# A change to a kernel

A Trainium2 kernel in raw Bass. Each change is traced through the code before it is run; then its result is given, and at the end why.

## The inputs

From the reference program:

~~~python
D_MODEL = 1024
BATCH = 1
SEQ = 256
DEPTH = 1
GRID_W = 64
CTX_LEN = 256
CHUNK = 128
RET_HEADS = 4
RET_DK = 128
RET_DV = 128
ML_HEADS = 4
ML_DH = 128
RET_W = RET_HEADS * RET_DK
RET_VW = RET_HEADS * RET_DV
ML_W = ML_HEADS * ML_DH
N_ML_GATES = 4 * ML_HEADS
FFN_HIDDEN = -((-8 * D_MODEL) // (3 * 256)) * 256
ROPE_BASE = 10000.0
EPS = 1e-6
IN_WIDTHS = (RET_W, RET_W, RET_VW, RET_VW, ML_W, ML_W, ML_W, ML_W, N_ML_GATES, D_MODEL, D_MODEL)
IN_COLS = sum(IN_WIDTHS)
DEPTH_2 = 2
NORM_EPS = 1e-6
NEG_INF = -1e30
A_HEADS = 8
A_KV_HEADS = 2
A_HEAD_DIM = 64
WINDOW = 128
A_BLOCK = 128
B_WIDTH = 512
B_GROUPS = 4
B_CHUNK = 128
C_HEADS = 8
C_Q_LORA = 384
C_KV_LORA = 256
C_NOPE = 64
C_ROPE = 32
C_V = 64
C_BLOCK = 128
D_WIDTH = 512
D_CONV = 3
N_EXPERTS = 16
EXPERT_FF = 1024
EC_FACTOR = 2
A_Q_W = A_HEADS * A_HEAD_DIM
A_KV_W = A_KV_HEADS * A_HEAD_DIM
EVEN_CTX_COLS = 2 * A_KV_W
EVEN_IN = EVEN_CTX_COLS + A_Q_W + 2 * B_WIDTH
EVEN_OUT = A_Q_W + B_WIDTH
def setup_inputs(seed=0):
    out = dict(first_inputs(seed))
    for name, value in second_inputs(seed + 1).items():
        if name != "x":
            out[name + "_2"] = value
    return out
def setup_inputs(seed=0):
    import zlib
    import numpy as np
    out = dict(_drawn_inputs(seed))
    spreads = {}
    factors = {'norm1_gain': 4.389,
     'norm2_gain': 7.098,
     'mod_b_2': 3.621,
     'norm2_g_2': 3.657,
     'ev_sink_2': 8.0,
     'ev_sgu_norm_g_2': 5.561,
     'ev_sgu_b_2': 2.891,
     'od_q_norm_g_2': 8.0,
     'od_w_uq_2': 2.916,
     'od_kv_norm_g_2': 8.0}
    for name, (base, spread) in spreads.items():
        noise = np.random.default_rng([zlib.crc32(name.encode()), seed]).standard_normal(out[name].shape)
        drawn = base * np.exp(spread * noise) if base else spread * noise
        out[name] = jnp.asarray(drawn.astype(out[name].dtype))
    for name, factor in factors.items():
        out[name] = (out[name] * factor).astype(out[name].dtype)
    return out
~~~

## The kernel

This version passes the check below. Parts that the changes do not touch are left out, as marked.

~~~python
from contextlib import ExitStack
import concourse.bass as bass
import numpy as np
from concourse import mybir
F32 = mybir.dt.float32
ACT = mybir.ActivationFunctionType
ALU = mybir.AluOpType
AX = mybir.AxisListType.X
P = 128
D = 1024
KD = D // P
N = 256
# ... lines 13 to 17 left out
EARLY, SLOTS = 6, 7
# ... lines 19 to 26 left out
C_ID, C_LE, C_GE, C_ONE, C_SWAP, C_SEL, C_IOTA, C_PICK, C_RT, C_END = 0, 128, 256, 384, 512, 640, 644, 676, 680, 714
# ... lines 28 to 100 left out
def weight_blocks(w):
# ... lines 102 to 141 left out
    eo = np.concatenate([w["ev_w_out_2"][0][pairs], w["ev_w_out_2"][0][512:]])
# ... lines 143 to 166 left out
    last = out[1, E - 1, 5].reshape(P, 4, 4, FF // 4)
# ... lines 168 to 211 left out
    def new(self, job, late=False):
        assert job not in self.place, job
        if late:
            b, self.next_late = self.next_late, 4 + (self.next_late - 3) % 4
        else:
            b, self.next_bank = self.next_bank, (self.next_bank + 1) % 8
        self.turns[b] += 1
        self.place[job] = (b, self.turns[b])
        return self.turns[b]
    def at(self, job):
        return self.place[job]
    def bank(self, job):
        return self.banks[:, self.at(job)[0], :]
    def is_free(self, job):
        b, turn = self.at(job)
        return self.drained[b], turn - 1
    def fills(self, job):
        return self.filled[self.at(job)[0]], 1
    def is_filled(self, job):
        b, turn = self.at(job)
        return self.filled[b], turn
    def is_drained(self, job):
        b, turn = self.at(job)
        return self.drained[b], turn
class Lane:
    def __init__(self, jobs, own, flag):
        self.jobs, self.own, self.flag = jobs, own, flag
        self.n, self.raised, self.last = 0, {}, None
    def steps(self):
        self.n += 1
        self.last = (self.own, self.n)
        return self.own, 1
    def raises(self, name):
        self.raised[name] = self.raised.get(name, 0) + 1
        self.last = (self.flag(name), self.raised[name])
        return self.flag(name), 1
    def frees(self, job):
        self.last = self.jobs.is_drained(job)
        return self.last[0], 1
def two_blocks(nc, t, widths, out):
    with ExitStack() as ctx:
        def sb(name, cols):
            return ctx.enter_context(nc.sbuf_tensor(name, [P, cols], F32))
        semaphores = {}
        def flag(name):
            if name not in semaphores:
                semaphores[name] = ctx.enter_context(nc.semaphore(name))
            return semaphores[name]
        ring = ctx.enter_context(nc.sbuf_tensor("ring", [P, SLOTS, 4096], F32))
        arena = sb("arena", 16384)
        xT = ctx.enter_context(nc.sbuf_tensor("xT", [P, KD, N], F32))
        cT = ctx.enter_context(nc.sbuf_tensor("cT", [P, KD, N], F32))
        hT = ctx.enter_context(nc.sbuf_tensor("hT", [P, 2, KD, N], F32))
# ... lines 265 to 267 left out
        mod = ctx.enter_context(nc.sbuf_tensor("mod", [P, 3, 48, 2], F32))
# ... lines 269 to 275 left out
        router_w = ctx.enter_context(nc.sbuf_tensor("router_w", [P, KD, 32], F32))
        banks = ctx.enter_context(nc.psum_tensor("banks", [P, 8, 512], F32))
        def carve(at, *shape):
            n = int(np.prod(shape))
            assert at + n <= 16384, (at, shape)
            v = arena[:, at:at + n]
            if len(shape) == 1:
                return v
            names = "abcd"[:len(shape)]
            return v.rearrange(f"p ({' '.join(names)}) -> p {' '.join(names)}",
                               **dict(zip(names[1:], shape[1:])))
# ... lines 287 to 291 left out
        hlat, hctx = hT[:, 0], hT[:, 1]
# ... lines 293 to 342 left out
        e_cat = carve(9216, KD, 512)
        e_pT = [carve(13312 + 1024 * i, 2, 4, P) for i in range(2)]
        e_bias = hctx.rearrange("p k n -> p (k n)")[:, 512:1024].rearrange("p (g n) -> p g n", g=4)
        act_sum = [carve(9216 + 1024 * i, 4, N) for i in range(4)]
# ... lines 347 to 414 left out
        index = {name: i for i, (name, _, _) in enumerate(blocks)}
        place, before, landed = {}, {}, {}
# ... lines 417 to 421 left out
        for name, _, _ in blocks:
# ... lines 423 to 440 left out
        jobs = Jobs(banks, filled, drained)
# ... lines 442 to 451 left out
        def arrives(name):
            return arrived[place[name]], landed[name]
        def slot(name, width):
            return ring[:, place[name], 0:4096 // width * width].rearrange("p (k n) -> p k n", n=width)
# ... lines 456 to 459 left out
        def expert_rows(name):
            s = place[name]
            if s == SLOTS + 1:
                parts = [cT[:, 0:4, :], cT[:, 4:8, :], hT[:, 1, 0:4, :], hT[:, 1, 4:8, :]]
                return [flat(a) for a in parts]
            if s == SLOTS + 4:
                quarters = (const[:, C_LE:C_LE + N], carve(16128, N), phase[:, R_SIN:R_SIN + N], flat(router_w[:]))
                return [carve(2048, FF), carve(2048 + FF, FF), phase[:, 0:FF], quarters]
# ... lines 468 to 471 left out
            base = carve(4096, 4096) if s == SLOTS else ring[:, s, :]
            return [base[:, FF * k:FF * k + FF] for k in range(4)]
# ... lines 474 to 481 left out
            return a.unsqueeze(2).broadcast_to((a.shape[0], a.shape[1], n))
        def over(a, n):
# ... lines 484 to 490 stand in the diff
                return [[x[:, 2 * (1 - r):2 * (1 - r) + 2, N * c:N * c + N] for c in range(2)] for r in range(2)]
            return [[x[:, 2 * c:2 * c + 2, N * (1 - r):N * (1 - r) + N] for c in range(2)] for r in range(2)]
# ... lines 493 to 501 left out
        def _(eng):
            mm = nc.tensor.matmul
            def used(name, job):
                last_job[name] = job
            def filler(o, n):
                for _ in range(n):
                    ins = mm(o, ones, const[:, C_ONE:C_ONE + N], start=True, stop=True)
# ... lines 509 to 516 left out
            def mod_rows(l, b):
                eng.wait_ge(*arrives(f"{l}{b}"))
                w = slot(f"{l}{b}", 512)
# ... lines 520 to 612 left out
            for n in ("rk", "rv", "mk", "mv"):
                eng.wait_ge(*arrives(n))
# ... lines 615 to 624 left out
                if n == "rv":
# ... lines 626 to 632 left out
                    turn("gate_cols", [(64 * (2 * y + c), r[0:64, P * c:P * c + P])
                                       for y, r in enumerate((row_g, row_e)) for c in range(TC)]).then_inc(*jobs.fills("gate_cols"))
# ... lines 635 to 637 left out
                    mm(o[:, 0:64], mc[0:64, :].broadcast_to((64, P)), ident[0:64, 0:64], start=True, stop=True).then_inc(*jobs.fills("mc_rep"))
# ... lines 639 to 662 left out
            for d in range(2):
                for a in range(2):
# ... lines 665 to 668 left out
                    project([(o[:, 129 * j:129 * j + 129],
                                      [(k_src[1][d][:, c, P * h:P * h + P], vc_m[:, c, h, :])
                                       for c in range(TC)]) for j, h in enumerate((2 * a, 2 * a + 1))]).then_inc(*jobs.fills(job))
            for n in ("rq", "mq", "rg", "mo"):
                eng.wait_ge(*arrives(n))
# ... lines 674 to 706 left out
            def branch_gate(b, a):
                eng.wait_ge(*arrives(f"bg{b}"))
# ... lines 709 to 768 left out
            eng.wait_ge(*arrives("r_up"))
            eng.wait_ge(*arrives("m_up"))
# ... lines 771 to 785 left out
            for b in range(2):
                eng.wait_ge(*arrives(f"wo{b}"))
# ... lines 788 to 798 left out
            for b in range(KF // 2):
                eng.wait_ge(*arrives(f"fi{b}"))
# ... lines 801 to 812 left out
                used(f"fi{b}", job)
            eng.wait_ge(*jobs.is_drained(f"fi{KF - 1}"))
            for b in range(KD):
                eng.wait_ge(*arrives(f"fo{b}"))
                w = slot(f"fo{b}", P)
# ... lines 818 to 822 left out
                used(f"fo{b}", job)
# ... lines 824 to 826 left out
            def even_kv(s):
                w = slot("ekv", 256)
# ... lines 829 to 835 left out
            def quarter_product(name, job, a, b, first, last):
                o = jobs.bank(job)
                for j in range(2):
                    for k in range(4):
                        lhs, rhs = (a, b) if name == "ew" else (b, a)
                        ins = mm(o[:, N * j:N * j + N], lhs[:, k, P * j:P * j + P], rhs[:, k, :],
                                 start=first and j + k == 0, stop=last and k == 3, skip_group_check=True)
                return ins
            def seven_begun(name):
                eng.wait_ge(*arrives(name))
# ... lines 846 to 866 stand in the diff
                eng.wait_ge(flag("part_copied"), 3 * i + 3)
# ... lines 868 to 874 stand in the diff
                    eng.wait_ge(*jobs.is_free(n))
            eng.wait_ge(*arrives("ekv"))
            even_kv(1)
            def conv_inputs(n, a):
                eng.wait_ge(*arrives(n))
                w = slot(n, 512)
# ... lines 881 to 884 left out
                project([(o[:, N * j:N * j + N],
                          [(w[:, k, P * (2 * a + j):P * (2 * a + j) + P], hlat[:, k, :])
                           for k in range(KD)]) for j in range(2)]).then_inc(*jobs.fills(job))
                used(n, job)
            def gate_product(g):
                job = f"em{g}"
# ... lines 891 to 895 left out
            def attention(tag, tiles, p, pT, scores, values):
                T = len(tiles)
                for i in range(T + PV_BEHIND):
                    if i < T:
# ... lines 900 to 904 left out
                        for y in range(2):
                            job = f"{tag}_s{i}{y}"
                            a, b = scores(s, c, j, y)
                            mm(jobs.bank(job)[:, 0:b.shape[-1]], a, b, start=True, stop=True).then_inc(*jobs.fills(job))
# ... lines 909 to 918 left out
                    if i >= PV_BEHIND:
# ... lines 920 to 933 left out
                        for y in range(2):
                            ins = mm(o[64 * y:64 * y + 64, N + P * c:N + P * c + P],
                                     att[:, n % 4, y:y + 1].broadcast_to((P, 64)), ident,
                                     start=True, stop=True, skip_group_check=True)
# ... lines 938 to 949 left out
            seven_begun("eq")
# ... lines 951 to 953 left out
            used("ekv", "e_v")
            seven_ended("eq")
            for n in ("ew", "eu"):
                seven_begun(n)
                seven_ended(n)
            eng.wait_ge(flag("rope_even"), 3)
            eng.wait_ge(*jobs.is_drained("e_v"))
            def routing_bias(l, streams):
                eng.wait_ge(flag("router_scaled"), l + 1)
                job = f"rb{l}"
                if jobs.new(job) > 1:
                    eng.wait_ge(*jobs.is_free(job))
                m = E * len(streams)
                mm(jobs.bank(job)[:, 0:m], ones, bias_part[:, 0:m], start=True, stop=True).then_inc(*jobs.fills(job))
            def routing_awaited(l, n):
                job = f"rt{l}"
# ... lines 970 to 976 stand in the diff
                        eng.wait_ge(*jobs.is_free(job))
                    o = jobs.bank(job)
                    sum_squares.n += 1
# ... lines 980 to 990 stand in the diff
                if jobs.new(job) > 1:
                    eng.wait_ge(*jobs.is_free(job))
                o = jobs.bank(job)
                for j in range(4):
                    ins = nc.tensor.transpose(o[:, P * j:P * j + P], (xT, cT)[s][:, 4 * a + j, P * c:P * c + P], ident)
                ins.then_inc(*jobs.fills(job))
            def e_scores(s, c, j, y):
                return (e_q[64 * y:64 * y + 64, j, N * s + P * c:N * s + P * c + P],
# ... lines 999 to 1029 stand in the diff
                for s in streams:
                    eng.wait_ge(*jobs.is_drained(f"rl{l}{s}"))
                    for c in range(TC):
                        n = 17 * (2 * s + c)
                        ins = mm(o[:, n:n + 17], router_part[s][:, P * c:P * c + P],
                                 const[:, C_RT + 17 * s:C_RT + 17 * s + 17], start=True, stop=True)
                ins.then_inc(*jobs.fills(job))
                half = (3, 1)[l]
                token_tiles = [(s, c, a) for s in streams for c in range(TC) for a in range(2)]
                for s, c, a in token_tiles[:half]:
                    tokens_turned(l, s, c, a)
                if jobs.new(f"fill{l}") > 1:
                    eng.wait_ge(*jobs.is_free(f"fill{l}"))
                if l == 1:
                    filler(jobs.bank(f"fill{l}")[:, 0:N], 3)
                eng.wait_ge(flag("affinities"), l + 1)
                if jobs.new(f"at{l}") > 1:
                    eng.wait_ge(*jobs.is_free(f"at{l}"))
                turn(f"at{l}", [(P * c, affp[:, c, :]) for c in range(TC)]).then_inc(*jobs.fills(f"at{l}"))
                for s, c, a in token_tiles[half:]:
                    tokens_turned(l, s, c, a)
                if l == 1:
                    filler(jobs.bank(f"fill{l}")[:, 0:N], 4)
                eng.wait_ge(flag("chosen"), l + 1)
                if jobs.new(f"mk{l}") > 1:
                    eng.wait_ge(*jobs.is_free(f"mk{l}"))
                turn(f"mk{l}", [(48 * c, mk[0:48, P * c:P * c + P]) for c in range(TC)]).then_inc(*jobs.fills(f"mk{l}"))
                filler(jobs.bank(f"fill{l}")[:, 0:N], 2).then_inc(*jobs.fills(f"fill{l}"))
                for a in range(2):
                    for s in streams:
                        if a == 0:
                            for c in range(TC):
                                eng.wait_ge(*jobs.is_drained(f"th{l}{s}{c}0"))
                                eng.wait_ge(*jobs.is_drained(f"th{l}{s}{c}1"))
                            eng.wait_ge(flag("selection"), sum(len(q) for q in ([0, 1], [0])[:l]) + s + 1)
                        gather_four(l, s, 0, a)
# ... lines 1066 to 1115 left out
            def experts(l, G):
# ... lines 1117 to 1123 left out
                def blocks_of(e, which):
                    for half in range(2):
                        j = 2 * which + half
                        name = f"x{l}_{6 * e + j}"
                        if name not in LAST_BLOCKS:
                            eng.wait_ge(*arrives(name))
# ... lines 1130 to 1417 left out
        def _(eng):
            def load(name):
                _, cols, src = blocks[index[name]]
# ... lines 1421 to 1520 left out
        def _(eng):
# ... lines 1522 to 1755 left out
            def parts_copied(name, first=0, last=3):
                i = SEVEN.index(name)
                d = seven_homes(name)
                for n in range(first, last):
                    home, part = ((d[0][0], "a"), (d[0][1], "a"), (d[1][1], "c"))[n]
                    eng.wait_ge(flag("part_pe"), 4 * i + n + 1)
                    A(home, two_tiles(jobs.bank(f"{name}_{part}")), ACT.Copy).then_inc(flag("part_copied"), 1)
# ... lines 1763 to 1783 left out
            parts_copied("ew")
# ... lines 1785 to 1788 left out
            seven_last("ew", ACT.Copy)
            parts_copied("eu", 0, 1)
# ... lines 1791 to 1793 left out
            parts_copied("eu", 1)
# ... lines 1795 to 1797 left out
            du = seven_homes("eu")
            eng.wait_ge(*jobs.is_drained("eu_x"))
            A(du[0][0], du[0][0], ACT.Gelu_apprx_tanh).then_inc(*act.raises("w_activated"))
            eng.wait_ge(flag("part_added"), 3)
            A(du[1][1], du[1][1], ACT.Gelu_apprx_tanh).then_inc(*act.raises("w_activated"))
            eng.wait_ge(*jobs.is_drained("eu_c"))
            A(du[0][1], du[0][1], ACT.Gelu_apprx_tanh).then_inc(*act.raises("w_activated"))
            seven_last("eu", ACT.Gelu_apprx_tanh)
            attention("ea", EVEN_TILES, e_p, e_pT, 64.0 ** -0.5, True)
# ... lines 1807 to 1816 stand in the diff
                A(rms4[:, 0:2 * ns], sums, ACT.Sqrt, scale=1.0 / D, bias=eps).then_inc(*act.raises("std"))
                eng.wait_ge(flag("logits"), l + 1)
                eng.wait_ge(*act.last)
                A(logit[:, 0:32 * ns], logit[:, 0:32 * ns], ACT.Exp).then_inc(*act.raises("router_exp"))
                eng.wait_ge(flag("rstd"), l + 1)
                for s in streams:
                    for c in range(TC):
                        for a in range(2):
                            job = f"th{l}{s}{c}{a}"
                            eng.wait_ge(*jobs.is_filled(job))
                            A(tokens_of[:, 2 * s + c, 512 * a:512 * a + 512], jobs.bank(job)[:, :], ACT.Copy,
                              scale=rstd4[:, 2 * s + c:2 * s + c + 1]).then_inc(*act.frees(job))
                eng.wait_ge(*jobs.is_filled(f"fill{l}"))
                A(small[:, 6:7], jobs.bank(f"fill{l}")[:, 0:1], ACT.Copy).then_inc(*act.frees(f"fill{l}"))
                for s in streams:
                    four_by_act(l, s, 0)
# ... lines 1833 to 1889 left out
                for c in range(3):
                    last_copied(c)
# ... lines 1892 to 1898 stand in the diff
            stds("o1", 1)
            stds("o1", 0)
            for s in (1, 0):
                scale_shift("o1", s, 2, s, 0, f"h5_{s}")
# ... lines 1903 to 1951 left out
                o = jobs.bank(f"ogc{a}")
                A(flat(o_gc[:, 2 * a:2 * a + 2, :]), o[:, :], ACT.Copy).then_inc(*act.frees(f"ogc{a}"))
# ... lines 1954 to 1960 stand in the diff
                A(hT[:, 0, 2 * a:2 * a + 2], xT[:, 2 * a:2 * a + 2], ACT.Square).then_inc(*act.raises("squares"))
                if a == 0:
# ... lines 1963 to 1965 left out
        def _(eng):
            dve = Lane(jobs, flag("dve_done"), flag)
            V = nc.vector
            TT, TS, STT = V.tensor_tensor, V.tensor_scalar, V.scalar_tensor_tensor
            stds_seen = [0]
            def mod_evac(l, b):
# ... lines 1972 to 1975 left out
                TT(mod[:, 0, 4 * b:4 * b + 4, :], o[:, 0:8].rearrange("p (c s) -> p c s", s=2),
                             columns(vec[:, v:v + 4], 2), ALU.add).then_inc(*dve.frees(f"modT_{l}{b}"))
# ... lines 1978 to 1982 left out
            def mod_sum(l, b):
                name = f"{l}{b}"
                L = MODL[l]
                w = slot(name, D)
                eng.wait_ge(*arrives(name))
                ns = MOD_STREAMS[name]
                for s in range(ns):
                    rows = sil_rows[0 if l == "a" else 2 + s]
                    for c in range(4):
                        eng.wait_ge(*dve.last)
                        STT(w[:, c, :] if s == ns - 1 else mod_junk, w[:, c, :], 1.0, rows, ALU.mult, ALU.mult,
                            accum_out=mod[:, L, 4 * b + c, s:s + 1]).then_inc(*dve.steps())
# ... lines 1995 to 2003 left out
            def gains(s, L, c, which, gain):
                eng.wait_ge(*dve.last)
                STT(gainA[:, s, :], mod[:, L, KD * which:KD * which + KD, c], 1.0, vec[:, gain:gain + KD], ALU.add, ALU.mult).then_inc(*dve.steps())
# ... lines 2007 to 2024 left out
            def affine(s, L, c, which, hname):
                eng.wait_ge(*dve.last)
                for k in range(1, KD, 2):
                    TS(hT[:, s, k, :], hT[:, s, k, :], gainA[:, s, k:k + 1], shift_of(L, which, c, k),
                       ALU.mult, ALU.add).then_inc(*dve.raises(hname))
            def scale_shift(tag, s, src, L, which, hname):
                o = reciprocal_rms(f"{tag}_ss{s}")
                divided = flag(f"{tag}_divided{s}")
                def shifted(a):
                    k = 2 * a + 1
                    eng.wait_ge(divided, a + 1)
                    TS(hT[:, s, k, :], hT[:, s, k, :], gainA[:, s, k:k + 1], shift_of(L, which, s, k),
                       ALU.mult, ALU.add).then_inc(*dve.raises(hname))
# ... lines 2038 to 2077 left out
            STT(lg, lg_raw, 0.0, segs[:, 0:8], ALU.min, ALU.subtract).then_inc(*dve.steps())
# ... lines 2079 to 2093 left out
            def gate_rows(s, which):
                eng.wait_ge(*jobs.is_filled(f"gates{s}"))
                o = jobs.bank(f"gates{s}")
                for y, r in enumerate((rI, rF)):
# ... lines 2098 to 2100 left out
                    TS(r[0:32, :], fwd(src), bias[0:32, :], None, ALU.add).then_inc(*dve.steps())
# ... lines 2102 to 2110 left out
                STT(rF[0:64, :], rF[0:64, :], 0.0, rL[0:64, :], ALU.min, ALU.subtract).then_inc(*dve.steps())
                eng.wait_ge(*dve.last)
                V.tensor_tensor_scan(rB[0:64, :], zero[0:64, :], rF[0:64, :], 0.0, ALU.add, ALU.add).then_inc(*dve.steps())
# ... lines 2114 to 2122 left out
            TT(rG[0:64, :], rI[0:64, :], rB[0:64, :], ALU.subtract).then_inc(*dve.steps())
            eng.wait_ge(*dve.last)
            TS(rG[0:64, :], rG[0:64, :], total[0:64, :], None, ALU.add).then_inc(*dve.steps())
# ... lines 2126 to 2186 left out
            for i, (n, x) in enumerate((("rk", rkT), ("rq", rqT))):
                for a in range(2):
                    eng.wait_ge(flag(f"ret_swapped_{n}"), a + 1)
                    o = ret_swapped[n][:, a, :]
                    o2 = o.rearrange("p (j n) -> p j n", j=2)
# ... lines 2192 to 2303 left out
            for b in range(KD):
                eng.wait_ge(*jobs.is_filled(f"fo{b}"))
                o = jobs.bank(f"fo{b}")
                STT(xT[:, b, :], o[:, 0:N], mod[:, 0, 40 + b, 0:1], xT[:, b, :], ALU.mult, ALU.add).then_inc(*dve.frees(f"fo{b}"))
# ... lines 2308 to 2313 left out
            def sgu_variance():
# ... lines 2315 to 2317 left out
                for c in range(4):
                    eng.wait_ge(*dve.last)
                    TS(e_w[:, c, :], e_w[:, c, :], lnst[:, c, 1:2], None, ALU.add).then_inc(*dve.steps())
                    eng.wait_ge(*dve.last)
                    STT(sgu_junk, e_w[:, c, :], 1.0, e_w[:, c, :], ALU.mult, ALU.mult, accum_out=lnst[:, c, 2:3]).then_inc(*dve.steps())
                raise_after("sgu_var")
            def sgu_scaled():
# ... lines 2325 to 2328 left out
                for c in range(4):
                    eng.wait_ge(*dve.last)
                    STT(e_w[:, c, :], e_w[:, c, :], lnst[:, c, 3:4], e_gain, ALU.mult, ALU.mult).then_inc(*dve.raises("sgu_v"))
            def gated_unit(g):
                eng.wait_ge(*jobs.is_filled(f"em{g}"))
                o = jobs.bank(f"em{g}")
                o3 = o[:, :].rearrange("p (c n) -> p c n", c=4)
# ... lines 2336 to 2340 left out
                TT(o3, o3, over(e_bias[:, g, :], 4), ALU.add).then_inc(*dve.steps())
                eng.wait_ge(*dve.last)
                TT(e_cat[:, 4 + g, :], o[:, :], e_u[:, g, :], ALU.mult).then_inc(*dve.frees(f"em{g}"))
            def attention(tag, tiles, scale, mask, with_sink, dst):
                T = len(tiles)
                for i in range(T + PV_BEHIND + 1):
# ... lines 2347 to 2357 left out
                    if i < T:
# ... lines 2359 to 2365 left out
                        for y in range(2):
                            eng.wait_ge(*jobs.is_filled(f"{tag}_s{i}{y}"))
                            o = jobs.bank(f"{tag}_s{i}{y}")
                            if mask and s == 0:
                                at, m = mask[c]
                                eng.wait_ge(*dve.last)
                                TT(o[:, at:at + P], o[:, at:at + P], m, ALU.add).then_inc(*dve.steps())
# ... lines 2373 to 2375 left out
                        if with_sink:
                            STT(a[:, 2:4], a[:, 0:2], -scale, neg_sink[:, j:j + 5:4], ALU.mult, ALU.min).then_inc(*dve.steps())
                            eng.wait_ge(*dve.last)
                            TT(a[:, 6:8], a[:, 2:4], sink[:, j:j + 5:4], ALU.add).then_inc(*dve.raises(f"neg_max_{tag}"))
                        else:
                            TS(a[:, 2:4], a[:, 0:2], -scale, None, ALU.mult).then_inc(*dve.raises(f"neg_max_{tag}"))
                    if 1 <= i <= T:
# ... lines 2383 to 2386 left out
                        if with_sink:
                            eng.wait_ge(*dve.last)
                            TT(a[:, 4:6], a[:, 4:6], a[:, 6:8], ALU.add).then_inc(*dve.steps())
# ... lines 2390 to 2395 left out
            TT(act_sum[0], hlat[:, 0:4], hlat[:, 4:8], ALU.add).then_inc(*dve.raises("activations_summed"))
            eng.wait_ge(flag("activations_summed"), 1)
            TT(act_sum[1], act_sum[0], hctx[:, 0:4], ALU.subtract).then_inc(*dve.raises("activations_summed"))
            TT(act_sum[2], hctx[:, 0:4], hlat[:, 0:4], ALU.subtract).then_inc(*dve.raises("activations_summed"))
            eng.wait_ge(flag("activations_summed"), 2)
            TT(act_sum[3], hctx[:, 4:8], act_sum[1], ALU.subtract).then_inc(*dve.raises("activations_summed"))
            def first_added(name):
                d = seven_homes(name)
                eng.wait_ge(flag("part_copied"), 3 * SEVEN.index(name) + 1)
                eng.wait_ge(*jobs.is_filled(f"{name}_x"))
                TT(d[0][0], d[0][0], two_tiles(jobs.bank(f"{name}_x")), ALU.add).then_inc(*dve.frees(f"{name}_x"))
            def rest_added(name):
                d = seven_homes(name)
                i = SEVEN.index(name)
                eng.wait_ge(flag("part_copied"), 3 * i + 3)
                eng.wait_ge(flag("part_pe"), 4 * i + 4)
                TT(d[1][1], d[1][1], two_tiles(jobs.bank(f"{name}_a")), ALU.add).then_inc(*dve.raises("part_added"))
                eng.wait_ge(*jobs.is_filled(f"{name}_c"))
                TT(d[0][1], d[0][1], two_tiles(jobs.bank(f"{name}_c")), ALU.add).then_inc(*dve.frees(f"{name}_c"))
# ... lines 2415 to 2421 left out
            def rope_sum(job, x, j, count, name, rows=slice(0, P)):
                eng.wait_ge(*jobs.is_filled(job))
                o = jobs.bank(job)[rows, 0:N * j]
                if j == 2:
                    o2 = o.rearrange("p (j n) -> p j n", j=2)
                    eng.wait_ge(*dve.last)
                    TT(o2, o2, over(sinA[rows, :], 2), ALU.mult).then_inc(*dve.steps())
                else:
                    eng.wait_ge(*dve.last)
                    TT(o, o, sinA[rows, :], ALU.mult).then_inc(*dve.steps())
                    o2 = o
                eng.wait_ge(flag(f"cos_{name}"), count)
                eng.wait_ge(*dve.last)
                TT(x, x, o2, ALU.add).then_inc(*dve.frees(job))
                raise_after(f"rope_{name}")
            for a, x in enumerate((e_k[:, 0:N].unsqueeze(1), e_q[:, 0:2, 0:N], e_q[:, 2:4, 0:N])):
# ... lines 2438 to 2443 left out
                TT(x, x, o, ALU.add).then_inc(*dve.steps())
                raise_after("rope_even")
            first_added("ew")
            rest_added("ew")
            first_added("eu")
            sgu_variance()
            rest_added("eu")
# ... lines 2451 to 2453 left out
            attention("ea", EVEN_TILES, 64.0 ** -0.5,
                      [(P, phase[:, M_HI:M_HI + P]), (0, phase[:, M_LO:M_LO + P])], True, e_cat)
            raise_after("att_out_even")
            def router_scaled(l, streams):
                L = 1 + l
                eng.wait_ge(flag("router_in"), 16)
                for s in streams:
                    gains(s, L, s, 4, V_M2 + 8 * l)
                for s in streams:
                    eng.wait_ge(*dve.last)
                    TT(router_w[:, :, E * s:E * s + E], rws[l], columns(gainA[:, s, :], E), ALU.mult).then_inc(*dve.steps())
                    TT(shifted_w[:, s], rws[l], columns(mod[:, L, 3 * KD:4 * KD, s], E), ALU.mult).then_inc(*dve.steps())
                    eng.wait_ge(*dve.last)
                    ins = V.tensor_reduce(bias_part[:, E * s:E * s + E], shifted_w[:, s].rearrange("p k e -> p e k"), AX, ALU.add)
                    if s != streams[-1]:
                        ins.then_inc(*dve.steps())
                ins.then_inc(*dve.raises("router_scaled"))
            def router_biased(l, streams):
# ... lines 2472 to 2487 stand in the diff
                for s in streams:
                    eng.wait_ge(*jobs.is_filled(f"rl{l}{s}"))
# ... lines 2490 to 2503 left out
                TT(by_stream, by_stream, bias, ALU.add).then_inc(*dve.steps())
# ... lines 2505 to 2507 left out
                TT(by_tile, by_tile, columns(mxr, E), ALU.subtract).then_inc(*dve.raises("logits"))
                eng.wait_ge(flag("router_exp"), l + 1)
                eng.wait_ge(*dve.last)
                V.tensor_reduce(mxr, by_tile, AX, ALU.add).then_inc(*dve.steps())
# ... lines 2512 to 2529 left out
                V.tensor_tensor_scan(counted[0:48, :], no[0:48, :], mk[0:48, :], 0.0, ALU.add, ALU.add).then_inc(*dve.steps())
# ... lines 2531 to 2674 left out
            TT(o_kr[64:96, 0:N], o_kr[64:96, 0:N], o[64:96, 0:N], ALU.add).then_inc(*dve.frees("osk"))
# ... lines 2676 to 2693 left out
        def _(eng):
# ... lines 2695 to 2707 left out
            for i, (n, x) in enumerate((("rk", rkT), ("rq", rqT))):
                if n == "rq":
# ... lines 2710 to 2716 left out
                    G.tensor_tensor(left, left, right, ALU.add).then_inc(*pool.steps())
# ... lines 2718 to 2738 left out
            G.tensor_tensor(ml, ml, mo, ALU.mult).then_inc(*pool.raises("ml_gated"))
            for n in range(KD):
                eng.wait_ge(*jobs.is_drained(f"up{n}"))
# ... lines 2742 to 2748 stand in the diff
                    eng.wait_ge(flag("part_pe"), 4 * i)
                G.tensor_tensor(t1, w[0][1], w[0][0], ALU.subtract).then_inc(*pool.raises("weights_summed"))
                eng.wait_ge(*pool.last)
                G.tensor_tensor(t2, w[1][1], t1, ALU.subtract).then_inc(*pool.raises("weights_summed"))
# ... lines 2753 to 2759 stand in the diff
            weights_summed("eq")
            fourth_summed("eq")
            weights_summed("ew")
# ... lines 2763 to 2767 left out
                eng.wait_ge(flag("even_swapped"), a + 2)
                x = e_q[:, 2 * a:2 * a + 2, 0:N]
                G.tensor_tensor(x, x, over(cosA, 2), ALU.mult).then_inc(*pool.raises("cos_even"))
# ... lines 2771 to 2776 stand in the diff
            G.tensor_tensor(o_kr[64:96, 0:N], o_kr[64:96, 0:N], cosA[64:96, :], ALU.mult).then_inc(*pool.raises("cos_kr"))
            eng.wait_ge(flag("kr_roped"), 1)
            eng.wait_ge(*pool.last)
# ... lines 2780 to 2790 left out
            for c in range(4):
# ... lines 2792 to 2796 left out
                G.tensor_tensor(out3[:, c, 1:N], out3[:, c, 1:N], o_hh[:, c, 0:N - 1], ALU.add).then_inc(*pool.steps())
# ... lines 2798 to 2800 left out
                G.tensor_tensor(out3[:, c, 0:N - 1], out3[:, c, 0:N - 1], o_hh[:, c, 1:N], ALU.add).then_inc(*pool.steps())
# ... lines 2802 to 2824 left out
~~~

## The check

Each version is built for the chip and then run in the instruction-level simulator with its race detector on. The run must end, and the outputs must be finite and agree with the reference within bounds. A version can fail by a data race, a semaphore race, a deadlock, NaN or inf, wrong values, a read of memory that it has not written, or a refusal by the build. The simulator fills memory that was never written with NaN and refuses most reads of bytes that still belong to an earlier tile.

## Change 1, to the kernel above

~~~diff
--- before.py
+++ after.py
@@ -484,7 +484,15 @@
             return a.unsqueeze(1).broadcast_to((a.shape[0], n, a.shape[1]))
         def quarters(a):
             return [[a[:, 4 * r:4 * r + 4, N * c:N * c + N] for c in range(2)] for r in range(2)]
-        SEVEN = ("eq", "ew", "eu")
+        SEVEN = ("eq", "ew", "eu", "eo0", "eo1")
+        out_sum = [carve(0, 4, N), carve(1024, 4, N), carve(8192, 4, N), hlat[:, 4:8]]
+        def seven_inputs(name):
+            if name in ("eq", "ew", "eu"):
+                return [[hctx[:, 0:4], hctx[:, 4:8]], [hlat[:, 0:4], hlat[:, 4:8]]], act_sum, 0
+            return [[e_cat[:, 4:8, N * s:N * s + N], e_cat[:, 0:4, N * s:N * s + N]] for s in (1, 0)], out_sum, 4
+        def seven_weights(name):
+            w = quarters(slot(name, 512))
+            return w[::-1] if name in ("eo0", "eo1") else w
         def seven_homes(name):
             x = {"eq": e_q, "ew": e_w, "eu": e_u}[name]
             if name == "ew":
@@ -846,21 +854,26 @@
                 for part in "acx":
                     if jobs.new(f"{name}_{part}") > 1 and part != "c":
                         eng.wait_ge(*jobs.is_free(f"{name}_{part}"))
-                w = quarters(slot(name, 512))
-                quarter_product(name, f"{name}_a", hctx[:, 0:4], w[0][0], True, False).then_inc(flag("part_pe"), 1)
-                quarter_product(name, f"{name}_x", hctx[:, 4:8], w[1][0], True, True).then_inc(*jobs.fills(f"{name}_x"))
+                w, a = seven_weights(name), seven_inputs(name)[0]
+                if name == "eo0":
+                    for g in range(4):
+                        eng.wait_ge(*jobs.is_drained(f"em{g}"))
+                quarter_product(name, f"{name}_a", a[0][0], w[0][0], True, False).then_inc(flag("part_pe"), 1)
+                if name == "eo0":
+                    for j in range(8):
+                        eng.wait_ge(*jobs.is_drained(f"ea_o{j}"))
+                quarter_product(name, f"{name}_x", a[0][1], w[1][0], True, True).then_inc(*jobs.fills(f"{name}_x"))
             def seven_ended(name):
                 i = SEVEN.index(name)
-                w = quarters(slot(name, 512))
-                s1, s2, s3, s4 = act_sum
-                eng.wait_ge(flag("activations_summed"), 2)
+                w, (a, (s1, s2, s3, s4), base) = seven_weights(name), seven_inputs(name)
+                eng.wait_ge(flag("activations_summed"), base + 2)
                 eng.wait_ge(flag("weights_summed"), 4 * i + 2)
                 eng.wait_ge(flag("part_copied"), 3 * i + 1)
                 quarter_product(name, f"{name}_a", s2, weight_sum[1], False, False).then_inc(flag("part_pe"), 1)
                 if jobs.at(f"{name}_c")[1] > 1:
                     eng.wait_ge(*jobs.is_free(f"{name}_c"))
                 quarter_product(name, f"{name}_c", s1, weight_sum[0], True, False).then_inc(flag("part_pe"), 1)
-                eng.wait_ge(flag("activations_summed"), 4)
+                eng.wait_ge(flag("activations_summed"), base + 4)
                 eng.wait_ge(flag("weights_summed"), 4 * i + 3)
                 eng.wait_ge(flag("part_copied"), 3 * i + 2)
                 quarter_product(name, f"{name}_a", s3, w[0][1], False, False).then_inc(flag("part_pe"), 1)
@@ -868,7 +881,7 @@
                 quarter_product(name, f"{name}_c", s4, w[1][1], False, True).then_inc(*jobs.fills(f"{name}_c"))
                 eng.wait_ge(flag("weights_summed"), 4 * i + 4)
                 eng.wait_ge(flag("part_added"), i + 1)
-                quarter_product(name, f"{name}_a", hlat[:, 4:8], w[0][0], False, True).then_inc(*jobs.fills(f"{name}_a"))
+                quarter_product(name, f"{name}_a", a[1][1], w[0][0], False, True).then_inc(*jobs.fills(f"{name}_a"))
                 used(name, f"{name}_a")
             for n in ("e_k", "e_v"):
                 if jobs.new(n) > 1:
@@ -970,7 +983,7 @@
                 if jobs.new(job) > 1:
                     eng.wait_ge(*jobs.is_free(job))
                 filler(jobs.bank(job)[:, 0:N], n)
-            def routing_round(l, streams, a):
+            def routing_round(l, streams, a, last=3):
                 for s in streams:
                     job = f"rl{l}{s}"
                     if a == 0 and jobs.new(job) > 1:
@@ -980,11 +993,11 @@
                     eng.wait_ge(flag("squares"), sum_squares.n)
                     for j in range(2):
                         mm(o[32 * j:32 * j + 32, 0:N], router_w[:, 2 * a + j, :], (xT, cT)[s][:, 2 * a + j, :],
-                           start=(a == 0), stop=(a == 3), skip_group_check=True)
+                           start=(a == 0), stop=(a == last), skip_group_check=True)
                     for j in range(2):
                         ins = mm(o[64 + 32 * j:96 + 32 * j, 0:N], ones[:, 0:32], hT[:, s, 2 * a + j, :],
-                                 start=(a == 0), stop=(a == 3), skip_group_check=True)
-                    if a == 3:
+                                 start=(a == 0), stop=(a == last), skip_group_check=True)
+                    if a == last:
                         ins.then_inc(*jobs.fills(job))
             def tokens_turned(l, s, c, a):
                 job = f"th{l}{s}{c}{a}"
@@ -999,31 +1012,16 @@
                         e_k[64 * y:64 * y + 64, N * s:512])
             attention("ea", EVEN_TILES, e_p, e_pT, e_scores,
                       lambda s, q, j, y: e_v[:, 2 * s + q, 64 * y:64 * y + 64])
-            for b in range(2):
-                eng.wait_ge(*arrives(f"eo{b}"))
-                w = slot(f"eo{b}", 512)
-                for a in range(4):
-                    job = f"eo{4 * b + a}"
-                    if jobs.new(job) > 1:
-                        eng.wait_ge(*jobs.is_free(job))
-                    o = jobs.bank(job)
-                    order = (4, 5, 6, 7, 0, 1, 2, 3)
-                    for i, k in enumerate(order):
-                        if b == 0 and a == 0:
-                            if k >= 4:
-                                eng.wait_ge(*jobs.is_drained(f"em{k - 4}"))
-                            else:
-                                eng.wait_ge(*jobs.is_drained(f"ea_o{k}"))
-                                eng.wait_ge(*jobs.is_drained(f"ea_o{4 + k}"))
-                        ins = mm(o[:, :], w[:, k, P * a:P * a + P], e_cat[:, k, :], start=(i == 0), stop=(i == 7))
-                    ins.then_inc(*jobs.fills(job))
-                    if 4 * b + a == 2:
-                        routing_bias(0, (0, 1))
-                    if 4 * b + a == 7:
-                        routing_awaited(0, 3)
-                    if 4 * b + a in (2, 4, 6, 7):
-                        routing_round(0, (0, 1), (2, 4, 6, 7).index(4 * b + a))
-                used(f"eo{b}", job)
+            seven_begun("eo0")
+            seven_ended("eo0")
+            seven_begun("eo1")
+            routing_bias(0, (0, 1))
+            routing_round(0, (1, 0), 0, 2)
+            routing_round(0, (1, 0), 1, 2)
+            seven_ended("eo1")
+            routing_round(0, (1, 0), 3, 2)
+            routing_awaited(0, 3)
+            routing_round(0, (1, 0), 2, 2)
             def routed(l, streams):
                 job = f"rt{l}"
                 o = jobs.bank(job)
@@ -1807,10 +1805,10 @@
             def routed(l, streams, residuals):
                 ns = len(streams)
                 eng.wait_ge(*act.last)
-                for a in range(4):
-                    for job in residuals[a]:
-                        eng.wait_ge(*jobs.is_drained(job))
-                    for s in streams:
+                for a, jobs_of in residuals:
+                    for s in streams[::-1]:
+                        if s in jobs_of:
+                            eng.wait_ge(*jobs.is_drained(jobs_of[s]))
                         A(hT[:, s, 2 * a:2 * a + 2], (xT, cT)[s][:, 2 * a:2 * a + 2], ACT.Square).then_inc(*act.raises("squares"))
                 eng.wait_ge(*jobs.is_filled(f"rt{l}"))
                 sums = jobs.bank(f"rt{l}")[:, 0:34 * ns].rearrange("p (g e) -> p g e", e=17)[:, :, 16]
@@ -1892,7 +1890,8 @@
             def last_copied(c):
                 eng.wait_ge(flag("experts_pe"), expert_at(1, E - 1, 6) + c)
                 A(last_parts[c], banks[:, c, 0:N], ACT.Copy).then_inc(flag("y_by_act"), 1)
-            routed(0, (0, 1), [[f"eo{2 * a}", f"eo{2 * a + 1}"] for a in range(4)])
+            routed(0, (0, 1), [(a, {1: f"eo{b}_{c}", 0: f"eo{b}_{d}"})
+                               for a, b, c, d in ((0, 0, "x", "a"), (1, 0, "c", "c"), (3, 1, "c", "c"), (2, 1, "x", "a"))])
             experts(0, 2)
             squares(1, cT, [[f"cl0115{n}"] for n in range(4)])
             squares(0, xT, [[f"cl0015{n}"] for n in range(4)])
@@ -1954,7 +1953,7 @@
             eng.wait_ge(flag("q_normed"), 1)
             eng.wait_ge(*jobs.is_filled("oq3"))
             attention("oa", ODD_TILES, o_p, o_pT, 96.0 ** -0.5, False)
-            routed(1, (0,), [[f"oo{a}"] for a in range(4)])
+            routed(1, (0,), [(a, {0: f"oo{a}"}) for a in range(4)])
             experts(1, 4)
             for a in range(4):
                 eng.wait_ge(*jobs.is_drained(f"cl1015{a}"))
@@ -2472,16 +2471,49 @@
                 eng.wait_ge(*jobs.is_filled(f"rb{l}"))
                 m = E * len(streams)
                 V.tensor_copy(router_bias[:, 0:m], jobs.bank(f"rb{l}")[:, 0:m]).then_inc(*dve.frees(f"rb{l}"))
-            router_scaled(0, (0, 1))
-            for n in range(KD):
-                eng.wait_ge(*jobs.is_filled(f"eo{n}"))
-                o = jobs.bank(f"eo{n}")
-                for s, x in enumerate((xT, cT)):
-                    ins = STT(x[:, n, :], o[:, N * s:N * s + N], mod[:, 1, 16 + n, s:s + 1], x[:, n, :],
+            (a11, a12), (a21, a22) = seven_inputs("eo0")[0]
+            o1, o2, o3, o4 = out_sum
+            eng.wait_ge(*dve.last)
+            TT(o1, a21, a22, ALU.add).then_inc(*dve.raises("activations_summed"))
+            eng.wait_ge(*dve.last)
+            TT(o2, o1, a11, ALU.subtract).then_inc(*dve.raises("activations_summed"))
+            dve.raised["part_copied"] = 3 * SEVEN.index("eo0")
+            def quarter_added(name, r, c, part):
+                b = int(name[2])
+                x, s = ((cT, 1), (xT, 0))[r]
+                o = jobs.bank(f"{name}_{part}")
+                for j in range(2):
+                    n = 4 * b + 2 * c + j
+                    ins = STT(x[:, n, :], o[:, N * j:N * j + N], mod[:, 1, 16 + n, s:s + 1], x[:, n, :],
                               ALU.mult, ALU.add)
-                ins.then_inc(*dve.frees(f"eo{n}"))
-                if n == 3:
-                    router_biased(0, (0, 1))
+                return ins
+            def quarters_added(name, between):
+                i = SEVEN.index(name)
+                eng.wait_ge(flag("part_pe"), 4 * i + 1)
+                quarter_added(name, 0, 0, "a").then_inc(*dve.raises("part_copied"))
+                between()
+                eng.wait_ge(*jobs.is_filled(f"{name}_x"))
+                eng.wait_ge(*dve.last)
+                quarter_added(name, 0, 0, "x").then_inc(*dve.frees(f"{name}_x"))
+                eng.wait_ge(flag("part_pe"), 4 * i + 2)
+                quarter_added(name, 0, 1, "a").then_inc(*dve.raises("part_copied"))
+                eng.wait_ge(flag("part_pe"), 4 * i + 3)
+                quarter_added(name, 1, 1, "c").then_inc(*dve.raises("part_copied"))
+                eng.wait_ge(flag("part_pe"), 4 * i + 4)
+                eng.wait_ge(*dve.last)
+                quarter_added(name, 1, 1, "a").then_inc(*dve.raises("part_added"))
+                eng.wait_ge(*jobs.is_filled(f"{name}_c"))
+                eng.wait_ge(*dve.last)
+                quarter_added(name, 0, 1, "c").then_inc(*dve.frees(f"{name}_c"))
+                eng.wait_ge(*jobs.is_filled(f"{name}_a"))
+                quarter_added(name, 1, 0, "a").then_inc(*dve.frees(f"{name}_a"))
+            def rest_of_sums():
+                TT(o3, a11, a21, ALU.subtract).then_inc(*dve.raises("activations_summed"))
+                eng.wait_ge(flag("activations_summed"), 6)
+                TT(o4, a12, o2, ALU.subtract).then_inc(*dve.raises("activations_summed"))
+                router_scaled(0, (0, 1))
+            quarters_added("eo0", rest_of_sums)
+            quarters_added("eo1", lambda: router_biased(0, (0, 1)))
             def routed(l, streams):
                 ns = len(streams)
                 m = 32 * ns
@@ -2742,7 +2774,7 @@
                 G.tensor_tensor(merged[:, n, :], merged[:, n, :], sig_m[:, n, :], ALU.add).then_inc(*pool.raises("merged"))
             def weights_summed(name):
                 i = SEVEN.index(name)
-                w = quarters(slot(name, 512))
+                w = seven_weights(name)
                 t1, t2 = weight_sum
                 eng.wait_ge(*arrives(name))
                 if i > 0:
@@ -2753,7 +2785,7 @@
                 G.tensor_tensor(w[0][1], w[1][1], w[0][1], ALU.subtract).then_inc(*pool.raises("weights_summed"))
                 eng.wait_ge(*pool.last)
             def fourth_summed(name):
-                w = quarters(slot(name, 512))
+                w = seven_weights(name)
                 eng.wait_ge(flag("part_pe"), 4 * SEVEN.index(name) + 1)
                 G.tensor_tensor(w[0][0], w[1][0], weight_sum[1], ALU.subtract).then_inc(*pool.raises("weights_summed"))
                 eng.wait_ge(*pool.last)
@@ -2771,6 +2803,11 @@
             fourth_summed("ew")
             weights_summed("eu")
             fourth_summed("eu")
+            eng.wait_ge(*jobs.is_filled("ea_o7"))
+            weights_summed("eo0")
+            fourth_summed("eo0")
+            weights_summed("eo1")
+            fourth_summed("eo1")
             eng.wait_ge(flag("odd_consts_in"), 16)
             eng.wait_ge(*jobs.is_drained("okr"))
             eng.wait_ge(*jobs.is_filled("osk"))
~~~

### Trace

1. Hunks, in order.
 - Setup: `SEVEN` gains "eo0", "eo1". `out_sum` takes arena 0..1024, 1024..2048, 8192..9216 and `hlat[:, 4:8]`. `seven_inputs` and `seven_weights` are new; the latter reverses the row quarters for eo.
 - PE: `seven_begun`/`seven_ended` are generalised with `base` 0 or 4. `routing_round` gains `last`. The eight eo projections become two seven-product groups with banks a, c, x each, and routing rounds in order 0, 1, 3, 2.
 - ACT: `routed` takes (a, jobs per stream) pairs, with streams reversed.
 - DVE: sums, `quarter_added`, `quarters_added`; `router_scaled` and `router_biased` move inside.
 - Pool: four more weight-sum calls behind `ea_o7`.

2. Is the algebra right? Call the row-0 inputs A11, A12 = e_cat 4:8 and 0:4 of stream 1; row 1 is stream 0. The reversed weights give B11 = rows 4:8, B21 = rows 0:4, which matches the k halves. The sums are o1 = A21+A22, o2 = o1−A11, o3 = A11−A21, o4 = A12−o2, the same forms as `act_sum`. The weights are T1 = B12−B11, T2 = B22−T1, T3 = B22−B12, T4 = B21−T2.
 Bank a holds P1, then P1+o2·T2, then +o3·T3, then +A22·T4. Bank c holds o1·T1, then +o4·B22. Bank x holds A12·B21. DVE adds a(P1) and x to (0,0); a(second) and final c to (0,1); c(first) and a(third) to (1,1); final a to (1,0). These are the four quarters of the product. No term is missing or doubled.

3. Are the destinations right? `x, s = ((cT, 1), (xT, 0))[r]`, `n = 4 * b + 2 * c + j`. For eo0, c=0 gives n 0,1 and c=1 gives n 2,3; eo1 gives 4,5 and 6,7. `quarter_product` with a name other than "ew" makes the weight stationary, so bank columns N*j hold channel tile j by 256 tokens. The gate scalar `mod[:, 1, 16 + n, s:s + 1]` is the removed code's. Shapes [P,256] agree, and only one tensor input is PSUM.

4. Do the counts run on? The eq, ew and eu groups end with part_pe 12, part_copied 9, part_added 3, activations_summed 4, weights_summed 12.
 - eo0 (i=3): PE raises part_pe 13..16. DVE starts from `dve.raised["part_copied"] = 3 * SEVEN.index("eo0")`, that is 9, and raises 10, 11, 12; PE asks for 10, 11 and 12. part_added becomes 4, and PE asks for `i + 1` = 4.
 - eo1 (i=4): part_pe 17..20, part_copied 13..15, part_added 5.
 - activations_summed goes 5, 6 (o1, o2), 7, 8 (o3, o4); PE waits for 6 and 8 in both groups.
 - Pool's weights_summed are 13..16 and 17..20; PE waits for 14, 15, 16 and 18, 19, 20.

5. part_copied now has increments from ACT and DVE: can a wait be met by the wrong one? DVE's tenth follows part_pe 13, which PE issues after eu's `eng.wait_ge(flag("part_copied"), 3 * i + 3)` = 9. All of ACT's increments are ordered before it.

6. Does a PSUM access overlap another engine's? PE's second write to bank a waits for part_copied 10, its third for 11, its second write to c for 12, and the fourth into a for part_added. Each count is raised by the second STT of the pair that reads that bank. VectorE is strict FIFO by the Trainium skill's TensorE page, so both reads are over. `start=first and j + k == 0` clears the bits once per group, and routing matmuls use other banks.

7. Bank rotation: number eo0's banks a, c, x as 0, 1, 2 relative; eo1 takes 3, 4, 5; rb0 6; rl01 7; rl00 0 again; rt0 1 again. rl00 waits for eo0_a drained, and DVE frees that at the end of eo0. rt0 needs eo0_c, freed just before it. No job waits on a later one.

8. Deadlock around eo1? PE issues eo1's P1 and x, then `routing_bias`, which waits for `router_scaled`; DVE raises it in eo0's `between`, needing of PE only part_pe 13. Rounds 0 and 1 need squares from eo0_x, eo0_a and eo0_c drained; all eo0 matmuls are already issued. DVE in eo1 adds P1, then `router_biased` needs rb0, issued before rounds 0 and 1. `seven_ended("eo1")` then finds part_copied 13. Rounds 3 and 2 follow all eo1 products. Nothing closes into a cycle.

9. Round order: ACT's list is a = 0, 1, 3, 2 with `streams[::-1]` = (1, 0); PE runs 0, 1, 3, 2 with (1, 0). Eight increments line up with `sum_squares.n`. The start is at a=0 and the stop and fill at `last=2`, the last round run. Layer 1 keeps `last=3` and a one-stream list.

10. ACT squares overwrite hT: does o4 in `hlat[:, 4:8]` die early? a=3, s=0 writes hlat 6:8 after eo1_c is drained; eo1_c's fill is on `s4, w[1][1]`, the last read of o4. a=2, s=0 waits for eo1_a, later still. Rounds 0 and 1 touch only hlat 0:4 and hctx 0:4. Each stream's square also waits for its channels' final addition: stream 1's a=0 for x, stream 0's for the final a, and a=1 and a=3 for final c, behind the (1,1) addition on the same FIFO.

11. DVE read after write: (0,0,"x") rereads cT after (0,0,"a"), with `eng.wait_ge(*dve.last)` on a later DVE instruction. (1,1,"a") and (0,1,"c") each wait for `dve.last` too. o2 waits for o1; o4 waits for 6, which is o2. o1's e_cat inputs are DVE's own, behind `dve.last`.

12. Pool in-place writes: T3 goes into w[0][1], which PE reads only as T3. T4 goes into w[0][0] after part_pe 4i+1, so P1 has read it. t1 and t2 are rewritten for eo1 after part_pe 16, past eo0's uses. The address of `weight_sum` is left out; the new `ea_o7` wait holds Pool until attention's values are done.

13. Older owners of out_sum bytes: o1 and o2 are issued after DVE's attention, which waited for every score bank; o3 and o4 come after part_pe 13, issued by PE after all attention matmuls. Expert homes printed lie at 2048..4096, 4096..8192 and 16128, clear of 0..2048 and 8192..9216. The addresses of `shifted_w` and `rws` are left out.

14. PE reads of e_cat: P1 waits for em0..3 drained, x for ea_o0..7 drained. `used(name, f"{name}_a")` keeps the slot until its last matmul. `seven_homes` is not called for eo in the printed lines.

15. Weighing: no fault was found. The riskiest access is o4 in `hlat[:, 4:8]` beside ACT's squares, closed by the `eo1_c` wait in the residual list. What remains is unseen placement of small buffers and unseen uses of the old job names. The forecast is a pass.

Verdict before the run: it passes the check (chance of passing: 82 in 100).

### Result

The version passed the check.

## Why change 1 passed

A near version failed with a data race:

~~~text
RaceCondition: Single-core race (core 0)
READ(xT) without proper synchronization with prior op WRITE(xT) which is DVE instruction #709, but this READ is only synchronized with DVE instructions through #706.
Prior Instruction I-10238 : DVE TensorScalarPtr wait:S[psum_filled_2]>=29 out=[dt.float32@xT_set:[[2048, 128], [1, 256]]] in=[dt.float32@banks_set+1024:[[4096, 128], [1, 256]], dt.float32@mod_set+128:[[288, 128], [1, 1]], dt.float32@xT_set:[[2048, 128], [1, 256]]] op0=AluOpType.mult reverse0=False op1=AluOpType.add reverse1=False apply_transpose=False is_tensor_scalar_addr=False is_scalar_tensor_tensor=True is_tensor_tensor_scan=False negate_second_output=False 
[cut]
~~~

From that version to this one:

~~~diff
--- before.py
+++ after.py
@@ -1017,8 +1017,8 @@
             seven_begun("eo1")
             routing_bias(0, (0, 1))
-            routing_round(0, (0, 1), 0, 2)
-            routing_round(0, (0, 1), 1, 2)
+            routing_round(0, (1, 0), 0, 2)
+            routing_round(0, (1, 0), 1, 2)
             seven_ended("eo1")
-            routing_round(0, (0, 1), 3, 2)
+            routing_round(0, (1, 0), 3, 2)
             routing_awaited(0, 3)
             routing_round(0, (1, 0), 2, 2)
~~~

The tightest place is the order in which PE meets the streams in the routing rounds. Apart from a wait for its bank in round 0, `routing_round` waits only on `eng.wait_ge(flag("squares"), sum_squares.n)` and then reads both `hT` and the residual `(xT, cT)[s]`. That count covers the residual only because ACT's square of the same stream comes after the drain of that stream's job.

ACT walks `for s in streams[::-1]`, so stream 1 squares first. PE must therefore call `routing_round(0, (1, 0), 0, 2)`. In round 0 the first count then stands for `cT`, gated by `eo0_x`, and the second for `xT`, gated by the final `eo0_a` drain. In this order `rl00` also takes the bank of `eo0_a`, so its bank wait asks for the same drain; in the near version it was created first and took another bank.

The near version called rounds 0, 1 and 3 with `(0, 1)`. PE's first count was then met by ACT's square of `cT`, while PE read `xT`. The message fits: a READ of `xT` was synchronized with DVE only through #706, and the write, #709, is an STT from a bank into the first channel of `xT`. Its input `mod_set+128` is the gate of channel 0 and stream 0, so it is the first STT of eo0's `quarter_added(name, 1, 0, "a")`. DVE's order puts the pair of `quarter_added(name, 0, 1, "c")` just before it, so #706 is likely the second STT of `quarter_added(name, 1, 1, "a")`, whose `part_added` PE had already waited for in `seven_ended("eo0")`. That pairing is only likely, since it takes one number per STT; the reading instruction is cut.

On a chip. No chip run of this version is shown, and a pass in the simulator leaves that open.

The trace in hindsight. The forecast was right. Step 9 decided it: ACT's `streams[::-1]` and PE's `(1, 0)` line up, which is what the near version broke; step 10 adds the drain each square waits for.

Step 7's recount holds: with `routing_round(0, (1, 0), 0, 2)` rl01 is created first, at relative 7, and rl00 second, at 0 again. 

Steps 12 and 13 left the addresses of `weight_sum`, `shifted_w` and `rws` open; the run settles them for the simulator only.

To carry over. When a consumer waits on one counter raised for several streams, check that producer and consumer walk the streams in the same order, and that each increment follows the final write of the buffer read after it.
